# A change to a kernel

A Trainium2 kernel in raw Bass. Each change is traced through the code before it is run; then its result is given, and at the end why.

## The inputs

From the reference program:

~~~python
D_MODEL = 2048
BATCH = 1
SEQ = 256
DEPTH = 1
D_INNER_A = 3 * D_MODEL // 2
HEAD_DIM_A = 64
N_HEADS_A = D_INNER_A // HEAD_DIM_A
N_GROUPS_A = 8
HEADS_PER_GROUP = N_HEADS_A // N_GROUPS_A
D_STATE_A = 128
CONV_A = 4
CHUNK = 256
CONV_DIM_A = D_INNER_A + 2 * N_GROUPS_A * D_STATE_A
D_S5 = D_MODEL // 2
S5_GROUP = 16
N_GROUPS_S5 = D_S5 // S5_GROUP
S5_STATE = 64
D_FF = 256 * ((8 * D_MODEL // 3 + 255) // 256)
CONV_FFN = 3
EPS = 1e-6
DT_MIN = 1e-3
DT_MAX = 1e-1
EIG_MAX = -1e-4
IN_COLS = D_INNER_A + CONV_DIM_A + N_HEADS_A + D_S5 + 2 * D_MODEL
kernel_name = "hybrid_ssd_s5_gated_convffn"
~~~

The reference program's inputs, by name, type and shape:

~~~text
x: float32 [1, 256, 2048]
norm_mix_w: float32 [1, 2048]
w_in: float32 [1, 2048, 13360]
conv_a_w: float32 [1, 4, 5120]
conv_a_b: float32 [1, 5120]
dt_bias: float32 [1, 48]
a_log: float32 [1, 48]
d_a: float32 [1, 48]
norm_a_w: float32 [1, 3072]
w_proj_a: float32 [1, 3072, 2048]
s5_lam_re: float32 [1, 64, 64]
s5_lam_im: float32 [1, 64, 64]
s5_log_dt: float32 [1, 64]
s5_b_re: float32 [1, 64, 64, 16]
s5_b_im: float32 [1, 64, 64, 16]
s5_c_re: float32 [1, 64, 16, 64]
s5_c_im: float32 [1, 64, 16, 64]
s5_d: float32 [1, 1024]
w_s5_glu: float32 [1, 1024, 4096]
w_out: float32 [1, 2048, 2048]
norm_ffn_w: float32 [1, 2048]
w_up: float32 [1, 2048, 11264]
conv_ffn_w: float32 [1, 3, 11264]
conv_ffn_b: float32 [1, 11264]
w_down: float32 [1, 5632, 2048]
norm_final_w: float32 [2048]
~~~

## The kernel

This version passes the check below. Parts that the changes do not touch are left out, as marked.

~~~python
import math
from contextlib import ExitStack
import numpy as np
import concourse.bass as bass
from concourse import mybir
F32, F32R, I32 = mybir.dt.float32, mybir.dt.float32r, mybir.dt.int32
ALU, ACTF = mybir.AluOpType, mybir.ActivationFunctionType
ds = bass.ds
P = 128
L = 256
D_MODEL, D_INNER, D_S5, D_FF = 2048, 3072, 1024, 5632
HEADS, GROUPS = 48, 8
HPG = HEADS // GROUPS
# ... lines 14 to 20 left out
ML = L + P
# ... lines 22 to 37 left out
class Tally:
    def __init__(self, eng, sem):
        self.eng, self.sem, self.n, self.i, self.per, self.start = eng, sem, 0, None, 0, 0
    def enter(self, i, per, first=0):
        self.i, self.per, self.first, self.start = i, per, first, self.n
    def leave(self, turns):
        assert self.n - self.start == self.per, f"{self.n - self.start} steps in a turn, not {self.per}"
        self.i, self.n = None, self.start + (turns - self.first) * self.per
    def begun(self, ins):
        ins.then_inc(self.sem, 1)
        self.n += 1
    def hold(self, but=0):
        n = self.n - but
        self.eng.wait_ge(self.sem, n if self.i is None else self.i * self.per + (n - self.first * self.per))
    def done(self, ins):
        self.begun(ins)
        self.hold()
def build_program(nc, a, out):
    ctx = ExitStack()
    with ctx:
        base = nc.sbuf_base + -nc.sbuf_base % 64
        room = nc.sbuf_usable_end - base
        K = 1024
# ... lines 61 to 85 left out
        bz = at("bz", [P, 2, P], F32, 138 * K)
# ... lines 87 to 99 left out
        W = 176 * K
        dec = [at(f"dec{k}", [P, HALF, ML], F32, W + k * 4608) for k in range(2)]
        xst = at("xst", [P, TPG, L], F32, W + 9216)
        xtok = at("xtok", [P, 2, HPG * 64], F32, W + 12288)
        cbm = at("cbm", [P, ML], F32, W + 15360)
        mask = at("mask", [P, ML], F32, W + 16896)
        mask_in = at("mask_in", [P, ML], F32, W + 18432)
        ident = at("ident", [P, P], F32, W + 19968)
        dtt = at("dtt", [P, 2, HEADS], F32, W + 20480)
        dtx, dte, dtd = (at(n, [P, L], F32, k * K) for n, k in (("dtx", 126), ("dte", 127), ("dtd", 124)))
        dtw = at("dtw", [P, 3, L], F32, 152 * K)
# ... lines 111 to 113 left out
        C = W + 21 * K
# ... lines 115 to 120 left out
        rs = at("rs", [P, L], F32, C + 8832)
        sq = at("sq", [P, 2, L], F32, 185 * K)
        sqacc = at("sqacc", [P, 2, L], F32, 187 * K)
        ones = at("ones", [P, P], F32, C + 9856)
        s5k = at("s5k", [P, 2, S5T], F32, C + 10368)
        dtp = at("dtp", [P, 3], F32, C + 10624)
        scr = nc.dram_tensor("decay_rows", (HEADS, L), F32).ap()
        psum = ctx.enter_context(nc.psum_tensor("psum", [P, 8, 512], F32))
        BU = [psum[:, 6:8, 0:L], psum[:, 4:6, L:2 * L]]
        YS5 = psum[:, 5, 0:L]
# ... lines 131 to 137 stand in the diff
        parm_in, s5_in, h_in, out_done, scr_w = map(sem, ("parm_in", "s5_in", "h_in", "out_done", "scr_w"))
        dec_in = [sem("dec_in0"), sem("dec_in1")]
# ... lines 140 to 152 stand in the diff
            sem, ("ubs_ready", "ncz_ready", "bu_used", "modulus_ready", "ubx_in", "ubx0_in"))
        th_ready, sincos, bu_ready, ang_ready, tab_ready, x5_ready, y5_ready, cz_ready, y5_out, y5_gelu, y5_hi, y5_lo = map(
            sem, ("th_ready", "sincos", "bu_ready", "ang_ready", "tab_ready", "x5_ready", "y5_ready", "cz_ready",
                  "y5_out", "y5_gelu", "y5_hi", "y5_lo"))
        tap_ready = sem("tap_ready")
        z_done, conv_done, xbc_done, staged, cb_ready, xp_ready, scan_ready, exp_ready, m_ready, y_ready = map(
            sem, ("z_done", "conv_done", "xbc_done", "staged", "cb_ready", "xp_ready", "scan_ready", "exp_ready",
                  "m_ready", "y_ready"))
        ns_free = sem("ns_free")
        ysum_ready, yz_ready, ysq_ready, yns_ready, yrs_ready, yv_ready, yhi_ready, ylo_ready = map(
            sem, ("ysum_ready", "yz_ready", "ysq_ready", "yns_ready", "yrs_ready", "yv_ready", "yhi_ready", "ylo_ready"))
        ga_sig, gb_sig, glu_sig, m_sum, m_hi, m_lo, conv2_done, silu2_done, f_sum, f_hi, f_lo = map(
            sem, ("ga_sig", "gb_sig", "glu_sig", "m_sum", "m_hi", "m_lo", "conv2_done", "silu2_done", "f_sum",
# ... lines 166 to 169 left out
        def sums(g, half):
            b = 2 * (g % 2)
            return psum[:, b:b + 2, half * L:half * L + L]
        @block.sync
        def _(sp):
            for c in range(4):
                sp.dma_start(xin[:, 4 * c:4 * c + 4, :], a["x"][:, 4 * c:4 * c + 4, :]).then_inc(x_in[c], 16)
                if c == 0:
                    sp.dma_start(parm[:, 0:KT], a["parm"][:, 0:KT]).then_inc(parm_in, 16)
                sp.dma_start(raw[:, c, :], a["w_u"][c]).then_inc(w_in[c], 16)
                if c == 1:
                    sp.dma_start(s5in[:, :, :], a["s5_lam"]).then_inc(s5_in, 16)
            sp.dma_start(dtp[0:HEADS, 0:2], a["dtp"]).then_inc(dtp_in, 16)
            for name in list(PHASES)[1:]:
                groups, quads, per = PHASES[name]
                if name == "zx":
                    sp.dma_start(parm[:, KT:], a["parm"][:, KT:]).then_inc(parm_rest, 16)
                    sp.dma_start(craw[:, :, :, :], a["s5_c"]).then_inc(c_in, 16)
                    sp.wait_ge(u_ready, 1)
                    sp.wait_ge(vlo_ready, 1)
                    for to, frm in ((0, 64), (64, 0)):
                        sp.dma_start(ubx0[to:to + 64, :], ub[frm:frm + 64, 0, :]).then_inc(ubx0_in, 16)
                with sp.Fori(0, groups // per) as i:
                    for j in range(per * quads):
# ... lines 194 to 199 stand in the diff
            for c in range(4):
                sp.wait_ge(v_ready, 4 + c + 1)
                sp.dma_start(out[:, 4 * c:4 * c + 4, :], vn[:, 4 * c:4 * c + 4, :]).then_inc(out_done, 16)
            sp.wait_ge(out_done, 64)
        @block.gpsimd
        def _(pool):
# ... lines 206 to 212 stand in the diff
                        row = 32 * at_r + 16 * g
                        pool.dma_start(bz[row:row + 16, k, 64 * g:64 * g + 64],
                                       a["s5_b"][ds(blk * 8 + (2 * r + g), 1), :, k, :]
                                       .rearrange("o c n -> (o c) n")).then_inc(b_in[r], 16)
            def swap_u(blk):
                for to, frm in ((0, 64), (64, 0)):
                    pool.dma_start(ubx[to:to + 64, :], ub[frm:frm + 64, ds(blk, 1), :]
                                   .rearrange("p o n -> p (o n)")).then_inc(ubx_in, 16)
            def load_decay(g, half):
                rows = scr[ds(g * HPG + half * HALF, HALF), :]
                for lo, off in ((0, 0), (P, L)):
# ... lines 224 to 231 stand in the diff
            nc.gpsimd.iota(iotai[:, :], pattern=[[1, L]], base=0, channel_multiplier=0).then_inc(const_ready, 1)
            step.done(nc.gpsimd.memset(ident[:, :], 0.0))
            nc.gpsimd.affine_select(out=ident[:, :], in_=ident[:, :], compare_op=ALU.not_equal, fill=1.0, base=0,
                                    pattern=[[-1, P]], channel_multiplier=1).then_inc(const_ready, 1)
            for m, keep in ((mask, ALU.is_gt), (mask_in, ALU.is_ge)):
                step.done(nc.gpsimd.memset(m[:, :], 1.0))
                for off, width in ((0, L), (L, P)):
                    nc.gpsimd.affine_select(out=m[:, off:off + width], in_=m[:, off:off + width], compare_op=keep,
                                            fill=0.0, base=0, pattern=[[1, width]],
                                            channel_multiplier=-1).then_inc(const_ready, 1)
            def both(to, x, c, y, op0, op1):
                step.done(G.tensor_scalar(s5p[:, 20, :], x, c, None, op0))
                step.done(G.tensor_tensor(to, s5p[:, 20, :], y, op1))
            def horner(to, x, coefs):
                step.done(G.tensor_scalar(to, x, coefs[0], None, ALU.mult))
                for c in coefs[1:]:
                    both(to, to, c, x, ALU.add, ALU.mult)
            def mul(to, x, y, op=ALU.mult):
                step.done(G.tensor_tensor(to, x, y, op))
# ... lines 251 to 257 stand in the diff
            mul(s[15], lam_im, lam_im)
            G.tensor_tensor(s[14], s[14], s[15], ALU.add).then_inc(s5_square, 1)
            step.done(G.tensor_scalar(s[1], s5in[:, 2, :], -87.0, 88.0, ALU.max, ALU.min))
            step.done(G.tensor_scalar(s[2], s[1], LOG2E, MAGIC, ALU.mult, ALU.add))
            step.done(G.tensor_scalar(s[2], s[2], MAGIC, None, ALU.subtract))
            both(s[1], s[2], -LN2_HI, s[1], ALU.mult, ALU.add)
            both(s[1], s[2], -LN2_LO, s[1], ALU.mult, ALU.add)
            horner(s[3], s[1], [1.0 / math.factorial(k) for k in range(7, 0, -1)])
            step.done(G.tensor_scalar(s5i[:, :], s[2], 127.0, 8388608.0, ALU.add, ALU.mult))
            both(s[4], s[3], 1.0, s5i[:, :].bitcast(F32), ALU.add, ALU.mult)
            mul(s[6], lam_im, s[4])
            step.done(G.tensor_scalar(s[6], s[6], 1.0 / (2 * math.pi), None, ALU.mult))
            step.done(G.tensor_scalar(s[7], s[6], MAGIC, None, ALU.add))
            step.done(G.tensor_scalar(s[7], s[7], MAGIC, None, ALU.subtract))
            mul(s[6], s[6], s[7], ALU.subtract)
            G.tensor_scalar(angle, s[6], 0.5, -0.5, ALU.min, ALU.max).then_inc(th_ready, 1)
            mul(s[5], s[0], s[4])
            step.done(G.tensor_scalar(s[5], s[5], -88.0, 1.0 / 256, ALU.max, ALU.mult))
            horner(s[8], s[5], [1.0 / math.factorial(k) for k in range(6, 0, -1)])
            for _ in range(8):
                both(s[8], s[8], 2.0, s[8], ALU.add, ALU.mult)
            G.tensor_scalar(modulus, s[8], 1.0, None, ALU.add).then_inc(modulus_ready, 1)
            pool.wait_ge(modulus_ready, 1)
            pool.wait_ge(sincos, 2)
            both(s[11], s[10], 2.0, s[10], ALU.mult, ALU.mult)
# ... lines 283 to 304 stand in the diff
            mul(s[16], s[16], s[17], ALU.add)
            mul(s[16], s[16], s[15])
            mul(s[18], s[13], s[0])
            mul(s[19], s[12], lam_im)
            mul(s[18], s[18], s[19], ALU.subtract)
            mul(s[18], s[18], s[15])
            def wide(k):
                return s5p[:, k:k + 1, :].rearrange("p o j -> p j o").to_broadcast([P, S5T, 16])
            cr, ci, t0, t1 = craw[:, 0], craw[:, 1], ctmp[:, 0], ctmp[:, 1]
            pool.wait_ge(c_in, 16)
            mul(t0, cr, wide(16))
            mul(t1, ci, wide(18))
            mul(cfold[:, 0], t0, t1, ALU.subtract)
            mul(t0, cr, wide(18))
            mul(t1, ci, wide(16))
            step.done(G.tensor_scalar(t0, t0, -1.0, None, ALU.mult))
            G.tensor_tensor(cfold[:, 1], t0, t1, ALU.subtract).then_inc(s5p_ready, 1)
            def fill_c(blk):
                for g in range(2):
                    rows, at_g = slice(64 * g, 64 * g + 64), slice(16 * g, 16 * g + 16)
                    G.tensor_copy(cz[rows, :, :, at_g], cfold[rows, :, ds(blk * 4, 4), :]
                                  .rearrange("p c r n -> p r c n")).then_inc(cz_ready, 1)
                    pool.wait_ge(cz_ready, blk * 2 + (g + 1))
# ... lines 328 to 334 stand in the diff
                pool.wait_ge(bu_ready, i * 2 + 2)
                G.tensor_copy(ubs[:, :], ub[:, ds(i + 1, 1), :].rearrange("p o n -> p (o n)")).then_inc(ubs_ready, 1)
                swap_u(i + 1)
                load_b(i + 1, 2)
# ... lines 339 to 346 stand in the diff
            load_decay(0, 1)
            with pool.Fori(0, GROUPS - 1) as i:
                for half in range(2):
                    pool.wait_ge(y_ready, i * 2 + (half + 1))
                    load_decay(i + 1, half)
            pool.wait_ge(unit_used, UNIT0["out"])
            pool.dma_start(h[:, :, :], a["x"]).then_inc(h_in, 16)
            for n in range(2):
# ... lines 355 to 357 left out
                with pool.Fori(0, 8 - n) as i:
                    pool.wait_ge(sqacc_ready, i + (9 * n + 1))
                    pool.wait_ge(sq_ready, i + (8 * n + 1))
                    nc.gpsimd.tensor_tensor(sqacc[:, :, :], sqacc[:, :, :], sq[:, :, :],
                                            ALU.add).then_inc(sqacc_ready, 1)
        @block.scalar
        def _(act):
            step = Tally(act, act_step)
            fn = nc.scalar.activation
            def split_hi(n, ahead=0):
# ... lines 368 to 371 left out
                fn(whi[:, s, :], raw[:, s, :], ACTF.Copy).then_inc(hi_ready, 1)
            def take_hsum(g, end, gi=0, ui=0):
# ... lines 374 to 377 left out
                fn(hsum[:, tiles, :], sums(g, 1)[:, tiles, :], ACTF.Copy).then_inc(hsum_ready, 1)
            def root(count, to, nth):
                fn(rs[:, :], NS, ACTF.Ln, bias=EPS, scale=1.0 / count).then_inc(ns_free, 1)
                act.wait_ge(ns_free, nth)
                fn(rs[:, :], rs[:, :], ACTF.Exp, scale=-0.5).then_inc(to, 1)
            def phase(name):
                groups, quads, per = PHASES[name]
                return groups // per, per, quads, UNIT0[name], GROUP0[name]
            def squares(c):
                act.wait_ge(x_in[c], 16)
                fn(xsq[:, c], xin[:, 4 * c:4 * c + 4, :], ACTF.Square).then_inc(xsq_ready, 1)
            def weighed_hi(c):
                act.wait_ge(x_in[c], 16)
# ... lines 391 to 396 stand in the diff
                split_hi(c)
            for c in range(3):
                squares(c)
                split_hi(4 + c)
            squares(3)
            split_hi(7)
            take_hsum(0, 4)
            def group_hsum(name, i, r):
                _, per, quads, u0, g0 = phase(name)
                take_hsum(g0 + r, u0 + (r + 1) * quads, i * per, i * (per * quads))
            def normed_hi(c):
                act.wait_ge(v_ready, c + 1)
                fn(act16[:, 4 * c:4 * c + 4, 0:L], xin[:, 4 * c:4 * c + 4, :], ACTF.Copy).then_inc(vhi_ready, 1)
# ... lines 410 to 414 left out
            for r in range(1, 4):
                for j in range(4):
                    split_hi(UNIT0["u"] + r * 4 + j)
                    if r == 1 and j == 0:
                        act.wait_ge(dtp_in, 16)
                        fn(dtp[0:HEADS, 2:3], dtp[0:HEADS, 1:2], ACTF.Exp).then_inc(dt_exp, 1)
                        act.wait_ge(dt_in, 1)
                        fn(dte[0:HEADS, :], dte[0:HEADS, :], ACTF.Exp).then_inc(dt_exp, 1)
                    if r == 2 and j == 3:
                        act.wait_ge(th_ready, 1)
                        fn(s5p[:, 9, :], s5k[:, 0, :], ACTF.Sin, scale=TWO_PI).then_inc(sincos, 1)
                        fn(s5p[:, 10, :], s5k[:, 0, :], ACTF.Sin, scale=TWO_PI / 2).then_inc(sincos, 1)
# ... lines 427 to 432 left out
            act.wait_ge(parm_rest, 16)
            def angles(tile):
                f = s5k[:, 0, ds(tile, 1)]
                step.begun(fn(ang[:, 0, :], iota[:, :], ACTF.Identity, scale=f))
                step.done(fn(ang[:, 1, :], iota[:, :], ACTF.Identity, scale=f, bias=0.25))
                fn(angm[:, :, :], ang[:, :, :], ACTF.Identity, bias=MAGIC).then_inc(angm_ready, 1)
            def sines(k, count):
                act.wait_ge(ang_ready, count)
                fn(tab[k][:, :, :], ang[:, :, :], ACTF.Sin, scale=-TWO_PI).then_inc(tab_ready, 1)
            def group_tap(name, i, r):
# ... lines 443 to 447 left out
                for t in range(2):
# ... lines 449 to 452 left out
                    ins = fn(to.rearrange("p o n -> p (o n)"), cpad[:, t, 3:3 + L], ACTF.Identity,
                             scale=col("conv_a_w", q * 4 + 3), bias=col("conv_a_b", q))
                ins.then_inc(tap_ready, 1)
            def group_silu(name, i, r):
# ... lines 457 to 459 left out
                if name == "zx" and r % 2 == 0:
                    act.wait_ge(sum_ready, i * per + (g0 + r + 1))
                    to = zx[:, ds(i * 4 + r, 2), 0, :]
                    fn(to, to, ACTF.Silu).then_inc(z_done, 1)
                elif name == "zx":
# ... lines 465 to 467 left out
                    fn(to, to, ACTF.Silu).then_inc(xbc_done, 1)
                else:
                    act.wait_ge(conv_done, i * per + (12 + r + 1))
                    to = bc[:, ds(i * 4 + r, 1), :, :].rearrange("p o c n -> p (o c) n")
                    fn(to, to, ACTF.Silu).then_inc(xbc_done, 1)
            def minus_c(blk, start):
                if start:
                    act.wait_ge(s5p_ready, 1)
                else:
                    act.wait_ge(y5_ready, blk)
                for g in range(2):
                    rows = slice(64 * g, 64 * g + 64)
                    fn(ncz[rows, :, 16 * g:16 * g + 16], cfold[rows, 0, ds(blk * 4, 4), :], ACTF.Copy,
                       scale=-1.0).then_inc(ncz_ready, 1)
            def mixer_turn(name, i, blk, prev):
                _, per, quads, u0, g0 = phase(name)
                start = prev[0] == "u"
                for r in range(per):
# ... lines 486 to 491 left out
                    if r >= 2 or not start:
                        act.wait_ge(x5_ready, blk * 4 + (r - 1))
                    sines(r % 2, blk * 4 + (r + 1))
                    hi(1)
                    group_tap(*before)
                    if not last:
                        act.wait_ge(tab_ready, blk * 4 + (r + 1))
                        angles(blk * 4 + (r + 1))
                    if r == 2:
                        minus_c(blk, start)
# ... lines 502 to 504 left out
            act.wait_ge(u_ready, 1)
            fn(ubs[:, :], ub[:, 0, :], ACTF.Copy).then_inc(ubs_ready, 1)
# ... lines 507 to 510 left out
            with act.Fori(1, 6) as i:
# ... lines 512 to 519 left out
            def group_hi(g):
                act.wait_ge(yv_ready, g + 1)
                fn(y_hl[:, ds(g * TPG, TPG), 0:L], zx[:, ds(g * TPG, TPG), 1, :], ACTF.Copy).then_inc(yhi_ready, 1)
            def gate_turn(i, prev):
# ... lines 524 to 526 left out
                def decay(half):
                    act.wait_ge(scan_ready, i * 2 + (half + 1))
                    fn(dec[half][:, :, :], dec[half][:, :, :], ACTF.Exp).then_inc(exp_ready, 1)
                def stage():
                    fn(bst[:, :], bc[:, ds(i, 1), 0, :].rearrange("p o n -> p (o n)"), ACTF.Copy).then_inc(staged, 1)
                    fn(xst[:, :, :], zx[:, ds(i * TPG, TPG), 1, :], ACTF.Copy).then_inc(staged, 1)
                if prev is None:
# ... lines 534 to 558 left out
                if prev is not None:
# ... lines 560 to 564 left out
                fn(zx[:, ds(i * TPG, TPG), 0, :], zx[:, ds(i * TPG, TPG), 1, :], ACTF.Square).then_inc(ysq_ready, 1)
# ... lines 566 to 568 left out
            with act.Fori(1, GROUPS) as i:
                gate_turn(i, i - 1)
            def proj_turn(i):
                _, per, quads, u0, g0 = phase("proj")
                start = isinstance(i, int)
                for r in range(per):
                    for j in range(quads):
# ... lines 576 to 580 left out
                        if j == 3:
# ... lines 582 to 584 left out
                            fn(to, to, ACTF.Sigmoid).then_inc(ga_sig, 1)
                    if start and r == 1:
                        fn(ub[:, :, :], ub[:, :, :], ACTF.Gelu_apprx_tanh).then_inc(y5_gelu, 1)
                    take_hsum(g0 + r, u0 + (r + 1) * quads, i * per, i * (per * quads))
                    if start and r == 1:
                        act.wait_ge(y5_gelu, 1)
                        act.wait_ge(ylo_ready, 8)
                        fn(yb_hl[:, :, 0:L], ub[:, :, :], ACTF.Copy).then_inc(y5_hi, 1)
            proj_turn(0)
            with act.Fori(1, 4) as i:
                proj_turn(i)
            def glu_sigmoid(g):
                act.wait_ge(sum_ready, g + (GROUP0["glu"] + 1))
                fn(tsum[:, 1, :], tsum[:, 1, :], ACTF.Sigmoid).then_inc(glu_sig, 1)
            def merged_hi(g):
                act.wait_ge(m_sum, g + 1)
                fn(act16[:, ds(g, 1), 0:L], gates[:, ds(g, 1), :], ACTF.Copy).then_inc(m_hi, 1)
            def glu_turn(i, r, prev):
                _, per, quads, u0, g0 = phase("glu")
                to = gates[:, ds(i * 2 + (16 + r), 1), :]
                fn(to, to, ACTF.Sigmoid).then_inc(gb_sig, 1)
                split_hi(u0 + r * 2 + RING, i * 4)
                if prev is not None:
                    glu_sigmoid(prev)
                split_hi(u0 + r * 2 + 1 + RING, i * 4)
                if prev is not None:
# ... lines 611 to 614 left out
            with act.Fori(1, 8) as i:
# ... lines 616 to 619 left out
            def weighed_h_hi(g):
                act.wait_ge(hw_ready, g + 1)
                act.nop(nofuse=True)
                fn(nw[:, ds(g * 2, 2), 0:L], hw[:, :, :], ACTF.Copy).then_inc(hwhi_ready, 1)
            def residual_phase(name, n, i, r, prev=None, last=False):
                groups, quads, per = PHASES[name]
                u0, g0 = UNIT0[name], GROUP0[name]
                for j in range(quads):
                    if not (last and r == per - 1 and j >= quads - RING):
                        split_hi(u0 + r * quads + j + RING, i * (per * quads))
                    if prev is not None and j == 1:
# ... lines 631 to 634 left out
                fn(sq[:, :, :], h[:, ds(i * (2 * per) + 2 * r, 2), :], ACTF.Square).then_inc(sq_ready, 1)
            residual_phase("out", 0, 0, 0)
            residual_phase("out", 0, 0, 1, 0)
            with act.Fori(1, 4) as i:
# ... lines 639 to 641 left out
            def ff_silu(g):
                act.wait_ge(conv2_done, g + 1)
                fn(tsum[:, 0, :], tsum[:, 0, :], ACTF.Silu).then_inc(silu2_done, 1)
            def ff_hi(g, skip=0):
                act.wait_ge(f_sum, g + 1)
                fn(ff[:, ds(g + skip, 1), 0:L], tsum[:, 0:1, :], ACTF.Copy).then_inc(f_hi, 1)
            def up_turn(i, r, prev, skip=0):
                _, per, quads, u0, g0 = phase("up")
                for j in range(4):
                    split_hi(u0 + r * 4 + j + RING, i * 8)
                    if prev is not None and j == 0:
                        ff_silu(prev)
                    if prev is not None and j == 2:
                        ff_hi(prev, skip)
                    if prev is None and j == 2:
# ... lines 657 to 661 left out
            with act.Fori(1, 8) as i:
# ... lines 663 to 666 left out
            with act.Fori(9, 22) as i:
# ... lines 668 to 677 left out
        def _(dve):
# ... lines 679 to 684 left out
            def add_halves(to, g, gi=0):
                dve.wait_ge(hsum_ready, gi + (g + 1))
                tiles = slice(0, 1 if g == GROUP0["dt"] else 2)
                V.tensor_tensor(to, sums(g, 0)[:, tiles, :], hsum[:, tiles, :], ALU.add).then_inc(sum_ready, 1)
            def wide_rs(n):
                return rs[:, :].rearrange("p (o n) -> p o n", o=1).to_broadcast([P, n, L])
            def horner(to, x, coefs):
                step.done(V.tensor_scalar(to, x, coefs[0], None, ALU.mult))
                for c in coefs[1:]:
                    step.done(V.scalar_tensor_tensor(to, to, c, x, ALU.add, ALU.mult))
            def mul(to, x, y, op=ALU.mult):
                step.done(V.tensor_tensor(to, x, y, op))
            def weighed_lo(c):
                dve.wait_ge(xwhi_ready, c + 1)
                for k in range(4 * c, 4 * c + 4):
                    ins = V.scalar_tensor_tensor(nw[:, k, L:2 * L], xin[:, k, :], col("norm_mix", k), nw[:, k, 0:L],
# ... lines 701 to 709 left out
            mul(xsq[:, 1], xsq[:, 1], xsq[:, 2], ALU.add)
            split_lo(6)
            dve.wait_ge(xsq_ready, 4)
            V.tensor_tensor(xsq[:, 1], xsq[:, 1], xsq[:, 3], ALU.add).then_inc(xsq_sum, 1)
            split_lo(7)
            def dt_inputs():
                dve.wait_ge(sum_ready, GROUP0["dt"] + 1)
                dve.wait_ge(rs_ready, 1)
                mul(tsum[:, 0, :], tsum[:, 0, :], rs[:, :])
                dve.wait_ge(dtp_in, 16)
                x = dtx[0:HEADS, :]
                step.done(V.tensor_scalar(x, tsum[0:HEADS, 0, :], dtp[0:HEADS, 0:1], None, ALU.add))
                V.scalar_tensor_tensor(dte[0:HEADS, :], x, -1.0, x, ALU.mult, ALU.min).then_inc(dt_in, 1)
            def dt_inverse():
                dve.wait_ge(dt_exp, 2)
                dve.wait_ge(iota_ready, 1)
                step.done(V.tensor_scalar(dtd[0:HEADS, :], dte[0:HEADS, :], 2.0, None, ALU.add))
                V.reciprocal(dtd[0:HEADS, :], dtd[0:HEADS, :]).then_inc(dt_inv, 1)
            def normed(c):
                for k in range(4 * c, 4 * c + 4):
                    ins = V.scalar_tensor_tensor(xin[:, k, :], xin[:, k, :], col("norm_mix", k), rs[:, :],
                                                 ALU.mult, ALU.mult)
                ins.then_inc(v_ready, 1)
            def normed_lo(c):
                dve.wait_ge(vhi_ready, c + 1)
                k = slice(4 * c, 4 * c + 4)
                V.tensor_tensor(act16[:, k, L:2 * L], xin[:, k, :], act16[:, k, 0:L], ALU.subtract).then_inc(vlo_ready, 1)
# ... lines 737 to 740 left out
            def u_scaled(r):
                dve.wait_ge(sum_ready, u_group(r) + 1)
                to = ub[:, 2 * r:2 * r + 2, :]
                V.tensor_tensor(to, to, wide_rs(2), ALU.mult).then_inc(u_ready, 1)
# ... lines 745 to 776 left out
            lo(14)
            normed_lo(3)
            lo(15)
            def phase(name):
                groups, quads, per = PHASES[name]
                return groups // per, per, quads, UNIT0[name], GROUP0[name]
            sin2, cos2 = [[tab[b][:, k:k + 1, :].to_broadcast([P, 2, L]) for b in range(2)] for k in range(2)]
            def s5_fractions(count):
# ... lines 785 to 798 stand in the diff
                step.hold()
                V.tensor_tensor(sx[:, 0, :], rot1[:, 0, :], rot2[:, 1, :], ALU.add).then_inc(bu_used, 1)
                step.begun(V.tensor_tensor(sx[:, 1, :], rot1[:, 1, :], rot2[:, 0, :], ALU.subtract))
            def s5_scan(tile):
                step.hold()
                m = s5k[:, 1, ds(tile, 1)].to_broadcast([P, L])
                for k in range(2):
                    step.begun(V.tensor_tensor_scan(sx[:, k, :], m, sx[:, k, :], 0.0, ALU.mult, ALU.add))
# ... lines 807 to 810 left out
            def conv_pair(to, tile, taps, w, b, ready, tap_done=False):
                for k in range(taps - (2 if tap_done else 1), -1, -1):
                    off = 3 - (taps - 1) + k
                    for t in range(2):
                        src, q = cpad[:, t, off:off + L], tile + t
                        if k == taps - 1:
                            ins = V.tensor_scalar(to[t], src, col(w, q * taps + k), col(b, q), ALU.mult, ALU.add)
                        else:
                            if not (tap_done and k == taps - 2):
                                step.hold(but=1)
                            ins = V.scalar_tensor_tensor(to[t], src, col(w, q * taps + k), to[t], ALU.mult, ALU.add)
# ... lines 822 to 824 left out
            def s5_out(blk):
                dve.wait_ge(y5_ready, blk + 1)
                to = ub[:, ds(blk, 1), :].rearrange("p o n -> p (o n)")
                V.scalar_tensor_tensor(to, to, col("s5_d", blk), YS5, ALU.mult, ALU.add).then_inc(y5_out, 1)
# ... lines 829 to 857 left out
            def mixer_turn(name, i, blk, prev):
                _, per, quads, u0, g0 = phase(name)
                start = prev[0] == "u"
                for r in range(per):
                    def lo(j):
                        split_lo(u0 + r * quads + j + RING, i * (per * quads))
                    before = (name, i, r - 1) if r else prev
                    last = name == "bc" and i == 1 and r == per - 1
# ... lines 866 to 877 stand in the diff
                    if r == 0 and not start:
                        s5_out(blk - 1)
                    s5_turn_on(r)
                    if not last:
                        s5_fractions(blk * 4 + (r + 2))
                    lo(3)
            s5_fractions(1)
            dve.wait_ge(modulus_ready, 1)
            dve.wait_ge(parm_rest, 16)
            mixer_turn("zx", 0, 0, ("u", 0, 2))
            with dve.Fori(1, 6) as i:
# ... lines 889 to 893 left out
            def group_norm(g):
                dve.wait_ge(yrs_ready, g + 1)
                for k in range(TPG):
                    x = zx[:, ds(g * TPG + k, 1), 1, :].rearrange("p o n -> p (o n)")
                    ins = V.scalar_tensor_tensor(x, x, col("norm_a", g * TPG + k), rs[:, :], ALU.mult, ALU.mult)
# ... lines 899 to 904 left out
            def gate_turn(i, prev):
# ... lines 906 to 908 left out
                def scan(half):
                    dve.wait_ge(dec_in[half], i * 32 + 32)
                    for k in range(HALF):
                        ins = V.tensor_tensor_scan(dec[half][:, k, :], dec[half][:, k, :], mask[:, :], 0.0,
                                                   ALU.add, ALU.mult)
                    ins.then_inc(scan_ready, 1)
                def blocks(half):
                    dve.wait_ge(exp_ready, i * 2 + (half + 1))
                    V.tensor_tensor(dec[half][:, :, :], dec[half][:, :, :],
                                    cbm[:, :].rearrange("p (o n) -> p o n", o=1).to_broadcast([P, HALF, ML]),
                                    ALU.mult).then_inc(m_ready, 1)
                def tokens():
# ... lines 921 to 926 stand in the diff
                            XP[k].rearrange("p (h n) -> p h n", h=HPG),
                            dtt[:, k, ds(i * HPG, HPG)].rearrange("p (h o) -> p h o", o=1).to_broadcast([P, HPG, 64]),
                            ALU.mult)
                    step.done(ins)
                if prev is None:
                    lo(0)
                    group_sums("bc", 1, 3)
                    scan(0)
# ... lines 935 to 959 left out
                if prev is None:
# ... lines 961 to 963 left out
                for k in range(TPG):
                    x = zx[:, ds(i * TPG + k, 1), 1, :].rearrange("p o n -> p (o n)")
                    ins = V.scalar_tensor_tensor(x, x, col("d_a", i * TPG + k), YY[k], ALU.mult, ALU.add)
                step.done(ins)
# ... lines 968 to 972 left out
                mul(t[0], t[0], t[1], ALU.add)
                V.tensor_tensor(t[0], t[0], t[2], ALU.add).then_inc(ysum_ready, 1)
# ... lines 975 to 977 left out
            with dve.Fori(1, GROUPS) as i:
# ... lines 979 to 981 left out
            def proj_turn(i):
                _, per, quads, u0, g0 = phase("proj")
                start = isinstance(i, int)
                for r in range(per):
# ... lines 986 to 995 left out
                    mul(to, tsum[:, :, :], to)
# ... lines 997 to 999 left out
            with dve.Fori(1, 4) as i:
# ... lines 1001 to 1003 left out
            def merge(g):
                gb, ga = gates[:, ds(g + 16, 1), :], gates[:, ds(g, 1), :]
                dve.wait_ge(glu_sig, g + 1)
                mul(tsum[:, 0, :], tsum[:, 0, :], tsum[:, 1, :])
                mul(tsum[:, 0:1, :], tsum[:, 0:1, :], gb)
                V.tensor_tensor(ga, ga, tsum[:, 0:1, :], ALU.add).then_inc(m_sum, 1)
# ... lines 1010 to 1013 left out
            def glu_turn(i, r, prev):
                _, per, quads, u0, g0 = phase("glu")
                split_lo(u0 + r * 2 + RING, i * 4)
                if prev is not None:
                    merge(prev)
                split_lo(u0 + r * 2 + 1 + RING, i * 4)
                if prev is not None:
# ... lines 1021 to 1024 left out
            with dve.Fori(1, 8) as i:
# ... lines 1026 to 1047 left out
            def residual_phase(name, i, r, prev=None, last=False):
                groups, quads, per = PHASES[name]
                u0, g0 = UNIT0[name], GROUP0[name]
                for j in range(quads):
                    if not (last and r == per - 1 and j >= quads - RING):
                        split_lo(u0 + r * quads + j + RING, i * (per * quads))
                    if prev is not None and j == 0:
# ... lines 1055 to 1058 left out
                    if prev is not None and j == 2 and name == "out":
# ... lines 1060 to 1063 left out
                mul(hg, hg, hsum[:, :, :], ALU.add)
                V.tensor_tensor(hg, sums(g0 + r, 0), hg, ALU.add).then_inc(sum_ready, 1)
            residual_phase("out", 0, 0)
            residual_phase("out", 0, 1, 0)
            with dve.Fori(1, 4) as i:
# ... lines 1069 to 1082 left out
            def up_turn(i, r, prev, skip=0):
                _, per, quads, u0, g0 = phase("up")
                for j in range(4):
                    split_lo(u0 + r * 4 + j + RING, i * 8)
                    if prev is not None and j == 1:
                        ff_product(prev)
                    if prev is not None and j == 3:
# ... lines 1090 to 1093 left out
                mul(cpad[:, :, 3:3 + L], cpad[:, :, 3:3 + L], wide_rs(2))
# ... lines 1095 to 1097 left out
            with dve.Fori(1, 8) as i:
# ... lines 1099 to 1104 left out
            with dve.Fori(9, 22) as i:
# ... lines 1106 to 1121 left out
        def _(pe):
            mm = nc.tensor.matmul
            def unit(name, r, q, act, i=0):
# ... lines 1125 to 1130 left out
                for k in range(4):
                    row = 4 * q + k
                    x = act[:, row + (KT if name == "down" and row >= KT else 0), :]
                    first, last = q == 0 and k == 0, q == quads - 1 and k == 3
# ... lines 1135 to 1137 left out
                    for t in tiles:
                        mm(psum[:, b + t, :], whi[:, s, cols(t)], x, start=first, stop=False)
                    for t in tiles:
                        ins = mm(psum[:, b + t, L:2 * L], wlo[:, s, cols(t)], x[:, 0:L], start=False, stop=last)
                ins.then_inc(unit_used, 1)
            def ones_sum(parts):
                for k, x in enumerate(parts):
                    ins = mm(NS, ones[:, :], x, start=k == 0, stop=k == len(parts) - 1)
                return ins
            pe.wait_ge(const_ready, 1)
            for k in range(24):
                mm(WARM, ones[:, :], ones[:, :], start=True, stop=True)
# ... lines 1150 to 1152 left out
            for q in range(4):
                unit("dt", 0, q, nw)
            pe.wait_ge(xsq_ready, 1)
            for k in range(4):
                mm(NS, ones[:, :], xsq[:, 0, k, :], start=k == 0, stop=False)
            pe.wait_ge(xsq_sum, 1)
            for k in range(4):
                ins = mm(NS, ones[:, :], xsq[:, 1, k, :], start=False, stop=k == 3)
            ins.then_inc(ns_ready, 1)
# ... lines 1162 to 1181 stand in the diff
                    pe.wait_ge(ubx_in, blk * 32)
                for k, u in enumerate((ubs, ubx0 if first else ubx)):
                    for j in (r, r + 1):
                        rows = slice(32 * (j ^ 2 * k), 32 * (j ^ 2 * k) + 32)
                        ins = mm(BU[j % 2][:, k, :], bz[rows, k, :], u[rows, :], start=True, stop=True)
                ins.then_inc(bu_ready, 1)
            def s5_products(blk):
                pe.wait_ge(cz_ready, blk * 2 + 2)
                pe.wait_ge(ncz_ready, blk * 2 + 2)
                pe.wait_ge(x5_ready, blk * 4 + 4)
# ... lines 1192 to 1196 left out
            def mixer_turn(name, i, blk, prev):
                for r in range(4):
                    for q in range(4):
                        if prev is None and r == 0:
                            pe.wait_ge(vlo_ready, q + 1)
                        unit(name, r, q, act16, i)
                        if q == 0 and r % 2 == 0:
                            s5_drive(blk, r, prev is None)
                        if q == 1 and r == 0 and prev is not None:
                            s5_products(prev)
            mixer_turn("zx", 0, 0, None)
            with pe.Fori(1, 6) as i:
                mixer_turn("zx", i, i, i - 1)
            with pe.Fori(0, 2) as i:
# ... lines 1211 to 1214 left out
            def gate_turn(i, prev):
                def heads(half):
                    pe.wait_ge(m_ready, i * 2 + (half + 1))
                    for k in range(HALF):
                        hd = half * HALF + k
                        y = YY[hd // 2][64 * (hd % 2):64 * (hd % 2) + 64]
                        x = slice(64 * hd, 64 * hd + 64)
                        mm(y, xtok[:, 0, x], dec[half][:, k, 0:L], start=True, stop=False)
                        ins = mm(y[:, P:L], xtok[:, 1, x], dec[half][:, k, L:ML], start=False, stop=True)
                    ins.then_inc(y_ready, 1)
                unit("gate", 0, 0, act16, i)
                if prev is not None:
                    unit("gate", 0, 1, act16, i)
                    group_squares(prev)
                else:
                    unit("gate", 0, 1, act16, i)
                    unit("gate", 0, 2, act16, i)
                    s5_products(7)
                    unit("gate", 0, 3, act16, i)
                    pe.wait_ge(y5_out, 8)
                pe.wait_ge(staged, i * 2 + 2)
# ... lines 1236 to 1241 stand in the diff
                ins.then_inc(xp_ready, 1)
                if prev is not None:
                    unit("gate", 0, 2, act16, i)
                    unit("gate", 0, 3, act16, i)
                unit("gate", 1, 0, act16, i)
                if prev is None:
                    for q in range(1, 4):
                        unit("gate", 1, q, act16, i)
# ... lines 1250 to 1253 left out
                if prev is not None:
# ... lines 1255 to 1257 left out
            with pe.Fori(1, GROUPS) as i:
                gate_turn(i, i - 1)
            def plain_turn(name, i, src, ready=None, need=None):
                groups, quads, per = PHASES[name]
                for r in range(per):
                    for q in range(quads):
                        if ready is not None and r == 0:
                            pe.wait_ge(ready, need(q))
                        unit(name, r, q, src, i)
                        if name == "proj" and ready is not None and r == 0 and q == 0:
                            group_squares(GROUPS - 1)
                        if name == "up" and ready is not None and r == 0 and q == 2:
                            pe.wait_ge(sqacc_ready, 9)
                            ones_sum([sqacc[:, k, :] for k in range(2)]).then_inc(ns_ready, 1)
            for name, src, ready, need in (("proj", y_hl, ylo_ready, lambda q: (4 * q + 3) // TPG + 1),
# ... lines 1273 to 1278 left out
                with pe.Fori(1, groups // per) as i:
                    plain_turn(name, i, src)
            pe.wait_ge(sqacc_ready, 17)
            for k in range(4):
                if k == 2:
                    pe.wait_ge(sq_ready, 16)
                ins = mm(NS, ones[:, :], (sqacc if k < 2 else sq)[:, k % 2, :], start=k == 0, stop=k == 3)
# ... lines 1286 to 1299 left out
def kernel(**inputs):
# ... lines 1301 to 1304 left out
    cut = np.cumsum([0, D_INNER, D_INNER, 1024, 1024, HEADS, D_S5, 2 * D_MODEL])
# ... lines 1306 to 1313 left out
    a = {
# ... lines 1315 to 1319 left out
        "dtp": np.ascontiguousarray(np.stack([v["dt_bias"][0], v["a_log"][0]], axis=1)),
# ... lines 1321 to 1325 left out
        "s5_b": np.ascontiguousarray(np.stack([v["s5_b_re"][0], v["s5_b_im"][0]]).transpose(1, 3, 0, 2)),
# ... lines 1327 to 1339 left out
~~~

## The check

Each version is built for the chip and then run in the instruction-level simulator with its race detector on. The run must end, and the outputs must be finite and agree with the reference within bounds. A version can fail by a data race, a semaphore race, a deadlock, NaN or inf, wrong values, a read of memory that it has not written, or a refusal by the build. The simulator fills memory that was never written with NaN and refuses most reads of bytes that still belong to an earlier tile.

## Change 1, to the kernel above

~~~diff
--- before.py
+++ after.py
@@ -131,7 +131,7 @@
         CB, XP = psum[:, 4, 0:ML], [psum[:, 5, 0:ML], psum[:, 6, 0:ML]]
         YY = [psum[:, 7, 0:L], psum[:, 7, L:2 * L], psum[:, 4, 0:L]]
         NS, WARM = psum[:, 7, 0:L], psum[:, 6, 0:P]
-        DTT = psum[:, 5, 0:2 * HEADS].rearrange("p (s h) -> p s h", s=2)
+        DTT = psum[:, 5, ML:ML + 2 * HEADS].rearrange("p (s h) -> p s h", s=2)
         def sem(name):
             return ctx.enter_context(nc.semaphore(name))
         x_in, w_in, b_in = [[sem(f"{n}{k}") for k in range(4)] for n in ("x_in", "w_in", "b_in")]
@@ -140,13 +140,13 @@
         hi_ready, lo_ready, unit_used, hsum_ready, sum_ready = map(
             sem, ("hi_ready", "lo_ready", "unit_used", "hsum_ready", "sum_ready"))
         dve_step, act_step, pool_step, const_ready = map(sem, ("dve_step", "act_step", "pool_step", "const_ready"))
-        c_in, parm_rest = sem("c_in"), sem("parm_rest")
+        c_in, parm_rest, b0_in = sem("c_in"), sem("parm_rest"), sem("b0_in")
         xsq_sum, xwhi_ready, xwlo_ready, hw_ready, hwhi_ready, hwlo_ready = map(
             sem, ("xsq_sum", "xwhi_ready", "xwlo_ready", "hw_ready", "hwhi_ready", "hwlo_ready"))
         xsq_ready, sq_ready, sqacc_ready, ns_ready, rs_ready, v_ready, vhi_ready, vlo_ready = map(
             sem, ("xsq_ready", "sq_ready", "sqacc_ready", "ns_ready", "rs_ready", "v_ready", "vhi_ready", "vlo_ready"))
-        dtp_in, dt_in, dt_exp, dt_row, dt_T, dt_v, dt_inv = map(
-            sem, ("dtp_in", "dt_in", "dt_exp", "dt_row", "dt_T", "dt_v", "dt_inv"))
+        dtp_in, dt_in, dt_exp, dt_row, dt_inv = map(
+            sem, ("dtp_in", "dt_in", "dt_exp", "dt_row", "dt_inv"))
         s5_square, s5_inv, s5p_ready, u_ready, iota_ready, angm_ready = map(
             sem, ("s5_square", "s5_inv", "s5p_ready", "u_ready", "iota_ready", "angm_ready"))
         ubs_ready, ncz_ready, bu_used, modulus_ready, ubx_in, ubx0_in = map(
@@ -194,6 +194,14 @@
                         n = UNIT0[name] + j
                         sp.wait_ge(lo_ready, i * (per * quads) + (n - RING + 1))
                         first = 4 if name == "u" else 0
+                        if name == "u" and j < 8:
+                            if j == 0:
+                                sp.wait_ge(const_ready, 2)
+                            r, g = j // 2, j % 2
+                            for k, at_r in ((0, r), (1, r ^ 2)):
+                                row = 32 * at_r + 16 * g
+                                sp.dma_start(bz[row:row + 16, k, 64 * g:64 * g + 64],
+                                             a["s5_b"][2 * r + g, :, k, :]).then_inc(b0_in, 16)
                         sp.dma_start(raw[:, n % RING, :],
                                      a["w_" + name][ds(i * (per * quads) + (first + j), 1), :, :]
                                      .rearrange("o p n -> (o p) n")).then_inc(w_in[n % RING], 16)
@@ -206,7 +214,7 @@
             step = Tally(pool, pool_step)
             G = nc.gpsimd
             nc.gpsimd.memset(ones[:, :], 1.0).then_inc(const_ready, 1)
-            step.done(nc.gpsimd.memset(bz[:, :, :], 0.0))
+            nc.gpsimd.memset(bz[:, :, :], 0.0).then_inc(const_ready, 1)
             def load_b(blk, r):
                 for k, at_r in ((0, r), (1, r ^ 2)):
                     for g in range(2):
@@ -224,8 +232,6 @@
                     pool.dma_start(dec[half][:, :, off:off + L - lo],
                                    rows[:, lo:L].rearrange("(o h) n -> o h n", o=1).to_broadcast([P, HALF, L - lo])
                                    ).then_inc(dec_in[half], 16)
-            for r in range(4):
-                load_b(0, r)
             nc.gpsimd.memset(cz[:, :, :, :], 0.0).then_inc(const_ready, 1)
             nc.gpsimd.memset(ncz[:, :, :], 0.0).then_inc(const_ready, 1)
             nc.gpsimd.memset(cpad[:, :, :], 0.0).then_inc(const_ready, 1)
@@ -251,7 +257,7 @@
             s = [s5p[:, k, :] for k in range(20)]
             lam_im, angle, modulus = s5in[:, 1, :], s5k[:, 0, :], s5k[:, 1, :]
             pool.wait_ge(s5_in, 16)
-            pool.wait_ge(const_ready, 10)
+            pool.wait_ge(const_ready, 11)
             G.tensor_copy(iota[:, :], iotai[:, :]).then_inc(iota_ready, 1)
             step.done(G.tensor_scalar(s[0], s5in[:, 0, :], EIG_MAX, None, ALU.min))
             mul(s[14], s[0], s[0])
@@ -283,22 +289,6 @@
             mul(s[12], modulus, s[11])
             mul(s[12], s[8], s[12], ALU.subtract)
             mul(s[13], modulus, s[9])
-            ratio, square, series = (dtw[0:HEADS, k, :] for k in range(3))
-            pool.wait_ge(dt_inv, 1)
-            pool.wait_ge(vlo_ready, 1)
-            mul(ratio, dtd[0:HEADS, :], dte[0:HEADS, :])
-            mul(square, ratio, ratio)
-            step.done(G.tensor_scalar(series, square, 1.0 / 13, None, ALU.mult))
-            for k in (11, 9, 7, 5, 3):
-                step.done(G.tensor_scalar(series, series, 1.0 / k, None, ALU.add))
-                mul(series, series, square)
-            step.done(G.tensor_scalar(series, series, 1.0, 2.0, ALU.add, ALU.mult))
-            mul(series, series, ratio)
-            step.done(G.tensor_scalar(square, dtx[0:HEADS, :], 0.0, None, ALU.max))
-            mul(series, series, square, ALU.add)
-            G.tensor_scalar(ratio, series, dtp[0:HEADS, 2:3], -1.0, ALU.mult, ALU.mult).then_inc(dt_row, 1)
-            pool.wait_ge(dt_row, 1)
-            pool.dma_start(scr[:, :], ratio).then_inc(scr_w, 16)
             pool.wait_ge(s5_inv, 1)
             mul(s[16], s[12], s[0])
             mul(s[17], s[13], lam_im)
@@ -328,7 +318,7 @@
             pool.wait_ge(s5p_ready, 1)
             fill_c(0)
             pool.wait_ge(u_ready, 4)
-            with pool.Fori(0, 7) as i:
+            def next_block(i):
                 pool.wait_ge(bu_ready, i * 2 + 1)
                 load_b(i + 1, 0)
                 load_b(i + 1, 1)
@@ -339,8 +329,28 @@
                 load_b(i + 1, 3)
                 pool.wait_ge(y5_ready, i + 1)
                 fill_c(i + 1)
+            next_block(0)
+            dt = rs[0:HEADS, :]
+            ratio, square, series = (dtw[0:HEADS, k, :] for k in range(3))
+            pool.wait_ge(dt_inv, 1)
+            pool.wait_ge(vlo_ready, 1)
+            pool.wait_ge(u_ready, 4)
+            mul(ratio, dtd[0:HEADS, :], dte[0:HEADS, :])
+            mul(square, ratio, ratio)
+            step.done(G.tensor_scalar(series, square, 1.0 / 13, None, ALU.mult))
+            for k in (11, 9, 7, 5, 3):
+                step.done(G.tensor_scalar(series, series, 1.0 / k, None, ALU.add))
+                mul(series, series, square)
+            step.done(G.tensor_scalar(series, series, 1.0, 2.0, ALU.add, ALU.mult))
+            mul(series, series, ratio)
+            step.done(G.tensor_scalar(square, dtx[0:HEADS, :], 0.0, None, ALU.max))
+            mul(dt, series, square, ALU.add)
+            G.tensor_scalar(ratio, dt, dtp[0:HEADS, 2:3], -1.0, ALU.mult, ALU.mult).then_inc(dt_row, 1)
+            pool.wait_ge(dt_row, 1)
+            pool.dma_start(scr[:, :], ratio).then_inc(scr_w, 16)
             pool.wait_ge(scr_w, 16)
-            pool.wait_ge(dt_v, 1)
+            with pool.Fori(1, 7) as i:
+                next_block(i)
             pool.wait_ge(bu_ready, 16)
             load_decay(0, 0)
             pool.wait_ge(y5_ready, 8)
@@ -391,6 +401,8 @@
                 for k in range(4 * c, 4 * c + 4):
                     ins = fn(nw[:, k, 0:L], xin[:, k, :], ACTF.Identity, scale=col("norm_mix", k))
                 ins.then_inc(xwhi_ready, 1)
+            act.wait_ge(const_ready, 1)
+            fn(rs[:, 0:1], ones[:, 0:1], ACTF.Copy)
             act.wait_ge(parm_in, 16)
             for c in range(4):
                 weighed_hi(c)
@@ -785,14 +797,11 @@
                 dve.wait_ge(angm_ready, count)
                 V.scalar_tensor_tensor(ang[:, :, :], angm[:, :, :], MAGIC, ang[:, :, :], ALU.subtract,
                                        ALU.subtract).then_inc(ang_ready, 1)
-            def s5_turn_back(r, count, half, first, dt):
+            def s5_turn_back(r, count, half, first):
                 if not first:
                     dve.wait_ge(x5_ready, count - 1)
                 dve.wait_ge(tab_ready, count)
                 dve.wait_ge(bu_ready, half)
-                if dt:
-                    dve.wait_ge(dt_T, 1)
-                    V.tensor_copy(dtt[:, :, :], DTT).then_inc(dt_v, 1)
                 V.tensor_tensor(rot1[:, :, :], BU[r % 2], cos2[r % 2], ALU.mult)
                 step.begun(V.tensor_tensor(rot2[:, :, :], BU[r % 2], sin2[r % 2], ALU.mult))
             def s5_inputs():
@@ -866,12 +875,10 @@
                     tile = blk * 4 + r
                     lo(0)
                     group_sums(*before)
-                    s5_turn_back(r, blk * 4 + (r + 1), blk * 2 + (r // 2 + 1), start and r == 0, start and r == 2)
+                    s5_turn_back(r, blk * 4 + (r + 1), blk * 2 + (r // 2 + 1), start and r == 0)
                     s5_inputs()
                     lo(1)
                     group_conv(*before)
-                    if r == 1 and start:
-                        dve.wait_ge(scr_w, 16)
                     s5_scan(tile)
                     lo(2)
                     cpad_free(*before)
@@ -921,6 +928,8 @@
                     dve.wait_ge(cb_ready, i + 1)
                     V.tensor_tensor(cbm[:, :], CB, mask_in[:, :], ALU.mult)
                     dve.wait_ge(xp_ready, i + 1)
+                    if prev is None:
+                        step.done(V.tensor_copy(dtt[:, :, :], DTT))
                     for k in range(2):
                         ins = V.tensor_tensor(
                             xtok[:, k, :].rearrange("p (h n) -> p h n", h=HPG),
@@ -1162,20 +1171,16 @@
             for r in range(3):
                 for q in range(4):
                     unit("u", r, q, nw)
-            pe.wait_ge(const_ready, 10)
+            pe.wait_ge(const_ready, 11)
             pe.wait_ge(u_ready, 1)
             def s5_drive(blk, r, first=False):
                 pe.wait_ge(ubs_ready, blk + 1)
                 if not (first and r == 0):
                     pe.wait_ge(bu_used, blk * 4 + r)
-                if first and r == 2:
-                    pe.wait_ge(dt_row, 1)
-                    for k in range(2):
-                        ins = nc.tensor.transpose(DTT[:, k, :], dtw[0:HEADS, 2, k * P:k * P + P],
-                                                  ident[0:HEADS, 0:HEADS])
-                    ins.then_inc(dt_T, 1)
-                for j in (r, r + 1):
-                    pe.wait_ge(b_in[j], blk * 64 + 64)
+                if first:
+                    pe.wait_ge(b0_in, 256)
+                for j in () if first else (r, r + 1):
+                    pe.wait_ge(b_in[j], blk * 64)
                 if first:
                     pe.wait_ge(ubx0_in, 32)
                 else:
@@ -1236,6 +1241,10 @@
                 c = bc[:, ds(i, 1), 1, :].rearrange("p o n -> p (o n)")
                 mm(CB[:, 0:L], bst[:, 0:P], c, start=True, stop=True)
                 mm(CB[:, L:ML], bst[:, P:L], c[:, P:L], start=True, stop=True).then_inc(cb_ready, 1)
+                if prev is None:
+                    pe.wait_ge(dt_row, 1)
+                    for k in range(2):
+                        nc.tensor.transpose(DTT[:, k, :], rs[0:HEADS, k * P:k * P + P], ident[0:HEADS, 0:HEADS])
                 for k in range(2):
                     for t in range(TPG):
                         ins = nc.tensor.transpose(XP[k][:, t * P:t * P + P], xst[:, t, k * P:k * P + P], ident[:, :])
~~~

### Trace

1. The diff in order.
   - `DTT` moves in PSUM bank 5 from columns 0:96 to 384:480.
   - `b0_in` is new; `dt_T` and `dt_v` go.
   - SP issues 16 loads of `bz` on `b0_in`.
   - The `bz` memset increments `const_ready`; the early `load_b(0, r)` calls go, and waits of 10 become 11.
   - The dt series leaves the early Pool code and comes after a peeled `next_block(0)`, with its dt result in `rs[0:HEADS]`.
   - ACT writes `rs[:, 0:1]` once, early.
   - DVE loses the `dt_T` wait, the `dtt` copy in turn 0 and `dve.wait_ge(scr_w, 16)`.
   - `dtt` is copied in gate turn 0. PE loses its early transposes, waits on `b0_in`, lowers the `b_in` count and transposes `rs` in gate turn 0.

2. `DTT` space. `ML` = 384, so the columns are 384:480 of 512, beside `XP[0]` at 0:384 of bank 5. Does an earlier tenant still live there? `BU[1]` covers columns 256:512 of banks 4 and 5. In gate turn 0 PE waits `y5_out` 8 first. That follows the block 7 products, which wait `x5_ready` 32, after every `BU` read. `YS5` at 0:256 is also read by then. The fp32 transposes accumulate nothing, so clearing bits in bank 5 harms nothing. Closed.

3. Reader of `DTT`. The transposes precede the XP transposes on PE, and the last of those increments `xp_ready`. DVE waits `xp_ready` 1 before `V.tensor_copy(dtt[:, :, :], DTT)`. The Trainium skill's tensor engine page has matmuls complete in program order, so the one increment covers DTT. `step.done` orders the copy before the `dtt` reads. Operand shapes are [48,128] in, a 48x48 identity and [128,48] out. Sound.

4. `const_ready`. The first two increments are now `ones`, then `bz`, both on Pool. ACT waits 1 and reads `ones`; SP waits 2 and writes `bz`. One added increment turns 10 into 11. The values agree.

5. `b0_in`. For j = 0, r=0, g=0: rows 0:16 with k=0, and rows 64:80 with k=1. For j = 7, r=3, g=1: rows 112:128 with k=0, and at_r = 1, rows 48:64 with k=1. That is 8 x 2 DMAs x 16 = 256, and PE waits for all 256. The predecessor `("u", 0, 2)` indicates three u groups in one turn, so `j < 8` runs once each. `s5_b` after its transpose is (group, 16, 2, 64), so the source slice is [16,64], equal to the destination.

6. `b_in` counts. Block 1 is now the first to use `load_b`: 4 DMAs x 16 = 64 per r, and the wait is `blk * 64` = 64. Block 7 waits 448 after seven loads. Block 1's first load waits `bu_ready` 1, which follows the `b0_in` wait. No hang and no overlap of SP and Pool writes.

7. `rs`. The early ACT copy touches column 0; the later `root` on the same strict-FIFO engine overwrites it, after waits on later ACT products. Pool writes rows 0:48 after `u_ready` 4 and `y5_ready` 1, when the normalising reads are past. The gate `root` for group 0 needs y sums that come after PE's transposes. PE waits `dt_row` 1. The printed lines suggest that these uses are ordered.

8. Dependency loop? Pool after `next_block(0)` needs `dt_inv`, `vlo_ready` and `u_ready`, all from work independent of dt. Block 2's `b_in` waits for Pool, and Pool waits for nothing from block 2. `scr_w` is completed before `load_decay`. No cycle is visible.

9. Lifetimes of the dt scratch. `dtw` is [P,3,L] at 152K: ratio 152K-153K, square 153K-154K, series 154K-155K. `dtx`, `dte` and `dtd` are at 126K, 127K and 124K. These are explicit addresses, and the neighbours' lines 61 to 85 and 87 to 99 are left out. What did the removed waits protect?

10. The old waits as evidence. In turn 0 at r=1, just before `s5_scan(tile)`, DVE waited `scr_w` 16; at r=2 it waited `dt_T` 1. The second also guarded the DTT read. The first guarded no read that DVE makes: `scr` is read only by `load_decay`, and Pool waits `scr_w` itself. So its apparent purpose is to keep a DVE write from r=1 onward off bytes that Pool's series or the row DMA still reads. The row DMA read slice 0 of `dtw`; PE read slice 2.

11. Which write could that be? `s5_scan` writes `sx`, already written at r=0 without such a wait. The new destination at r=1 is the one of `s5_turn_on(1)`, kept for four tiles until `s5_products`. A tile of two 1K planes per r with slot 1 at 152K would hit ratio and square at r=1 and series at r=2. That matches the two old waits, but the defining line is left out, so it remains an inference.

12. The new order on that reading. Pool runs `next_block(0)`, which passes `y5_ready` 1, then writes `dtw` slices and starts the DMA from `ratio`. PE issues block 0's products after q == 1 of turn 1. From then on DVE runs block 1: its x writes at r=1 and r=2 wait for `tab_ready`, `bu_ready` and PE, none of which wait for the dt series. Block 1's `b_in` loads were issued inside `next_block(0)`, before the series. Only block 2 is held back by Pool. So block 1's writes at r=1..3 and Pool's some twenty dt steps run together with no wait either way.

13. Does `y5_ready` 1 close it? It frees block 0's tiles for rewriting, which is exactly when DVE may rewrite them for block 1. It does not keep DVE out. If the alias is instead with a temporary of block 0, the same lack holds: `dtx`, `dte` and `dtd` written early must survive turn 0 with no DVE wait left. A race detector needs only the missing order.

14. `iota_ready` before writing `dtd`, and `vlo_ready` before writing `dtw`, likewise point to heavy sharing of these addresses. Neither wait holds back a writer that comes later.

15. Weighing. Counts, PSUM placement, `rs` and the `bz` loads close. The open place is the dt scratch, now used one block later with `dve.wait_ge(scr_w, 16)` removed and nothing on DVE in its stead. The likely first failure is an unordered pair between a DVE write in block 1 and Pool or its row DMA on 152K-155K. The layout lines are unprinted, so a pass remains possible.

Verdict before the run: it fails with a data race (chance of passing: 35 in 100).

### Result

The version passed the check.

## Why change 1 passed

A near version deadlocked:

~~~text
DeadlockException: Deadlock detected!
simulate(): machine quiescent with 43 timeline(s) still parked — deadlock:
  core 0 I-11195: parked on SemWait { wait: SyncWait { sync_type: semaphore, id: 120, ant_name: Some("lo_ready"), wait_mode: sem_ge_reg, wait_value: None, wait_reg: Some("SP_tmp_347") }, receive_overhead_ns: 0 }
  core 0 I-1645: parked on SemWait { wait: SyncWait { sync_type: semaphore, id: 168, ant_name: Some("y5_ready"), wait_mode: sem_ge_imm, wait_value: Some(1), wait_reg: None }, receive_overhead_ns: 35 }
[cut]
~~~

From that version to this one:

~~~diff
--- before.py
+++ after.py
@@ -349,7 +349,7 @@
             pool.wait_ge(dt_row, 1)
             pool.dma_start(scr[:, :], ratio).then_inc(scr_w, 16)
+            pool.wait_ge(scr_w, 16)
             with pool.Fori(1, 7) as i:
                 next_block(i)
-            pool.wait_ge(scr_w, 16)
             pool.wait_ge(bu_ready, 16)
             load_decay(0, 0)
@@ -880,6 +880,4 @@
                     lo(1)
                     group_conv(*before)
-                    if r == 1 and start:
-                        dve.wait_ge(scr_w, 16)
                     s5_scan(tile)
                     lo(2)
~~~

The easiest place to break was the dt chain between Pool and DVE. `next_block(0)` now runs before the dt series and, before its last step `fill_c(1)`, waits for `y5_ready` 1. PE gives that only after `s5_products(0)`, which needs `x5_ready` 4, so DVE must finish r=3 of turn 0. The near version still held DVE at r=1 on `dve.wait_ge(scr_w, 16)`, while the only increment of `scr_w` came from Pool after `next_block(0)`. That is a cycle: DVE waits for Pool, Pool for PE, PE for DVE.

The message fits. The instruction parked on `y5_ready` 1 is likely Pool's wait, and the one on `lo_ready` is SP, starved of DVE's later `split_lo`. The DVE wait itself is likely in the cut part.

This version drops the DVE wait, so turn 0 runs through. DVE reads nothing of `scr`; `load_decay` does, on Pool, behind `pool.wait_ge(scr_w, 16)`. That wait now stands before the loop, so the loads of block 2 and later follow the finished row DMA. PE still gets its dt through `dt_row`, and DVE gets `DTT` through `xp_ready`. The rule comes from the code's wait graph and the message.

On a chip. No chip run of this version is shown, and a pass in the simulator leaves that open.

The trace in hindsight. The forecast was wrong. Steps 10 to 13 rested on the removed `dve.wait_ge(scr_w, 16)` as evidence that `dtw` shares bytes with a DVE tile written in block 1. No printed line gives such a tile, and step 11 chose its layout to fit the guess. Step 13 then took the missing order as enough, although a race between these SBUF accesses also needs shared bytes. The run reported no race there.

Step 8 looked for cycles only in the new code. It also called `dt_inv` independent of dt, although `dt_inverse` is dt work on DVE; what holds is that it does not depend on Pool's dt series. It did not put the removed wait into the new order. `pool.wait_ge(y5_ready, i + 1)`, `pe.wait_ge(x5_ready, blk * 4 + 4)` and the later increment of `scr_w` show that keeping it must deadlock, which gives its removal a reason other than carelessness. Step 14 adds weight from `iota_ready` and `vlo_ready` without addresses. In step 12 the "some twenty" dt steps are 18. The second worry, over `dtx`, `dte` and `dtd`, was likewise not borne out by the run. The counts in steps 2 to 6 hold.

To carry over. When a producer is moved behind a wait on a later stage, trace every old wait on its semaphore for a cycle. Do not count a wait removed between two engines' SBUF accesses as a race unless printed lines show two accesses that share bytes.
